# A change to a kernel

A Trainium2 kernel in raw Bass. Each change is traced through the code before it is run; then its result is given, and at the end why.

## The inputs

From the reference program:

~~~python
D_MODEL = 1024
BATCH = 1
SEQ = 1024
DEPTH = 2
DEC_BATCH = 8
DEC_SEQ = 8
PAST_LEN = 8192
PAGE_SIZE = 128
N_EVEN = (DEPTH + 1) // 2
N_ODD = DEPTH // 2
HEAD_DIM = 64
SB_HEADS = 8
SB_WIDTH = SB_HEADS * HEAD_DIM
SB_BLOCK = 128
SSM_WIDTH = D_MODEL // 2
SSM_GROUP = 16
SSM_GROUPS = SSM_WIDTH // SSM_GROUP
SSM_STATE = 64
DIL_PATTERNS = ((128, 1), (512, 4), (2048, 16))
DIL_HEADS = 4
DIL_WIDTH = DIL_HEADS * HEAD_DIM
DIL_BLOCK = 128
ML_HEADS = 4
ML_HEAD_DIM = 128
ML_WIDTH = ML_HEADS * ML_HEAD_DIM
ML_CHUNK = 64
D_FF = 4 * D_MODEL
ROPE_THETA = 10000.0
LN_EPS = 1e-5
DN_ALPHA = (2 * DEPTH) ** 0.25
DN_BETA = (8 * DEPTH) ** -0.25
EVEN_IN = 3 * SB_WIDTH + SSM_WIDTH
EVEN_OUT = SB_WIDTH + SSM_WIDTH
ODD_IN = 3 * len(DIL_PATTERNS) * DIL_WIDTH + 4 * ML_WIDTH + 2 * ML_HEADS
ODD_OUT = DIL_WIDTH + ML_WIDTH
kernel_name = "hybrid_sb_s5_dilated_mlstm_step"
~~~

The reference program's inputs, by name, type and shape:

~~~text
x_prompt: float32 [1, 1024, 1024]
x_sample: float32 [8, 8, 1024]
cache_sb_kv: float32 [1, 640, 128, 2, 8, 64]
state_ssm: float32 [1, 8, 2, 32, 64]
cache_dil0_kv: float32 [1, 8, 128, 2, 4, 64]
cache_dil1_kv: float32 [1, 8, 512, 2, 4, 64]
cache_dil2_kv: float32 [1, 8, 2048, 2, 4, 64]
state_mlstm_c: float32 [1, 8, 4, 128, 128]
state_mlstm_n: float32 [1, 8, 4, 128]
state_mlstm_m: float32 [1, 8, 4]
page_table: int32 [8, 64]
w_in_even: float32 [1, 1024, 2048]
w_out_even: float32 [1, 1024, 1024]
sb_bias: float32 [1, 8]
ssm_lambda_re: float32 [1, 32, 64]
ssm_lambda_im: float32 [1, 32, 64]
ssm_log_dt: float32 [1, 32]
ssm_b_re: float32 [1, 32, 64, 16]
ssm_b_im: float32 [1, 32, 64, 16]
ssm_c_re: float32 [1, 32, 16, 64]
ssm_c_im: float32 [1, 32, 16, 64]
ssm_d: float32 [1, 32, 16]
ssm_w_glu: float32 [1, 512, 512]
w_in_odd: float32 [1, 1024, 4360]
w_out_odd: float32 [1, 768, 1024]
mlstm_b_if: float32 [1, 2, 4]
ln_mix_g: float32 [2, 1024]
ln_mix_b: float32 [2, 1024]
ln_ffn_g: float32 [2, 1024]
ln_ffn_b: float32 [2, 1024]
ffn_w1: float32 [2, 1024, 4096]
ffn_w2: float32 [2, 4096, 1024]
~~~

## The kernel

This version passes the check below. Parts that the changes do not touch are left out, as marked.

~~~python
from contextlib import ExitStack
import numpy as np
import concourse.bass as bass
import concourse.mybir as mybir
F32 = mybir.dt.float32
I32 = mybir.dt.int32
F32R = mybir.dt.float32r
ALU = mybir.AluOpType
ACT = mybir.ActivationFunctionType
AX = mybir.AxisListType
P = 128
SEQ = 1024
DB, DS = 8, 8
NSMP = DB * DS
NT = SEQ + NSMP
D = 1024
KD = D // P
TT = 9
NTP = TT * P
N_SLICES = [(0, 512), (512, 512), (1024, NSMP)]
EPS = 1e-5
ALPHA = 4 ** 0.25
PAST = 8192
SBH, HD = 8, 64
PAGE, NPAGES = 128, 64
ZCAP = 40.0
# ... lines 27 to 32 stand in the diff
        self.ident = ctx.enter_context(nc.sbuf_tensor("ident", [P, P], F32))
        self.eps = ctx.enter_context(nc.sbuf_tensor("eps", [P, 1], F32))
        self.sems = []
        self.x = self.xT = None
# ... lines 37 to 43 stand in the diff
    def sem(self, name):
        self.sems.append(self.nc.alloc_semaphore(name))
        return self.sems[-1]
    def next_stage(self):
        self.nc.clear_and_free_semaphores(self.sems)
        self.sems = []
        self.nc.all_engine_barrier()
class Ahead:
    def __init__(self, K, name, shape, source, side="right"):
        self.K, self.source, self.ctx = K, source, ExitStack()
# ... lines 54 to 66 left out
    def __init__(self, eng, sem, base=0):
        self.eng, self.sem, self.n, self.base = eng, sem, 0, base
# ... lines 69 to 72 left out
def load_inputs(K):
    nc, io = K.nc, K.io
    loaded, const_set = K.sem("in_loaded"), K.sem("in_const")
    with nc.Block() as block:
        @block.sync
        def _(sp):
# ... lines 79 to 81 left out
            sp.dma_start(K.ident[:, :], io["c_ident"]).then_inc(loaded, 16)
# ... lines 83 to 87 left out
def norm_and_turn(K, tag, gain=None, bias=None, outs=None, parts=None, ahead=None):
# ... lines 89 to 91 left out
    with ExitStack() as ctx:
        sb = lambda name, shape: ctx.enter_context(nc.sbuf_tensor(f"{tag}_{name}", shape, F32))
        gb, pad, padded = sb("gb", [P, 2, D]), sb("pad", [P, NTP - NT]), K.sem(tag + "_pad")
        stats, agg, std, rstd = sb("stats", [P, TT, 2, 6]), sb("agg", [P, TT, 2]), sb("std", [P, TT]), sb("rstd", [P, TT])
        banks = [ctx.enter_context(nc.psum_tensor(f"{tag}_t{i}", [P, 4, P], F32)) for i in range(4)]
# ... lines 97 to 100 left out
        with nc.Block() as block:
# ... lines 102 to 114 left out
            def _(v):
# ... lines 116 to 123 left out
                def normalise(t):
# ... lines 125 to 127 left out
                    v.tensor_scalar(K.x[0:r, t, :], K.x[0:r, t, :], agg[0:r, t, 0:1], rstd[0:r, t:t + 1],
                                    ALU.subtract, ALU.mult).then_inc(centred, 1)
# ... lines 130 to 133 left out
                def copy_out(t):
                    r = rows_of(t)
                    if low is not None:
                        for h in range(2):
                            v.wait_ge(high, 2 * t + h + 1)
                            f, cols = slice(4 * h, 4 * h + 4), slice(t * P, t * P + r)
                            v.tensor_tensor(low[:, f, cols], banks[(2 * t + h) % 4][:, :, 0:r], high_part[:, f, cols].bitcast(F32), ALU.subtract).then_inc(copied[h], 1)
                        return
                    v.wait_ge(turned, 2 * t + 2)
                    v.tensor_copy(K.xT[:, 4:8, t * P:t * P + r], banks[(2 * t + 1) % 4][:, :, 0:r]).then_inc(copied[1], 1)
# ... lines 144 to 153 left out
            def _(g):
                if low is not None and high_part.shape[2] > NT:
                    g.memset(pad[:, :], 0.0).then_inc(padded, 1)
                    g.wait_ge(padded, 1)
                    for part in (high_part, low):
                        g.tensor_copy(part[:, :, NT:], pad[:, :].unsqueeze(1).to_broadcast([P, KD, NTP - NT])).then_inc(padded, 1)
# ... lines 160 to 167 left out
            def _(a):
                for t in range(TT + 1):
# ... lines 170 to 173 left out
                    if low is not None and t >= 1:
                        r = rows_of(t - 1)
                        for h in range(2):
                            u = 2 * (t - 1) + h
                            a.wait_ge(turned, u + 1)
                            a.activation(high_part[:, 4 * h:4 * h + 4, (t - 1) * P:(t - 1) * P + r], banks[u % 4][:, :, 0:r],
                                         ACT.Copy).then_inc(high, 1)
                    elif turn and t >= 1:
                        r = rows_of(t - 1)
                        a.wait_ge(turned, 2 * t - 1)
                        a.activation(K.xT[:, 0:4, (t - 1) * P:(t - 1) * P + r], banks[(2 * t - 2) % 4][:, :, 0:r],
                                     ACT.Copy).then_inc(copied[0], 1)
            @block.tensor
            def _(pe):
                if turn:
                    for t in range(TT):
# ... lines 190 to 192 left out
                        for h in range(2):
                            u = 2 * t + h
                            if u >= 4:
                                pe.wait_ge(copied[h], t - 1)
                            for c in range(4):
                                f = (4 * h + c) * P
# ... lines 199 to 204 stand in the diff
    flat = lambda ap: ap.rearrange("p a b -> p (a b)")
    with ExitStack() as ctx:
        sb = lambda name, shape, dt=F32: ctx.enter_context(nc.sbuf_tensor("pe_" + name, shape, dt))
        raw = [sb(f"raw{i}", [P, KD, HALF]) for i in range(2)]
        wH, wL = ([sb(f"{n}{i}", [P, KD, HALF], F32R) for i in range(2)] for n in ("wh", "wl"))
        kn = sb("kn", [P, 2, 512])
        banks = [ctx.enter_context(nc.psum_tensor(f"pe_b{i}", [P, 512], F32)) for i in range(8)]
# ... lines 212 to 215 left out
        SLABS = [(col + HALF * half, dst, half) for col, dst in ((512, T["kT"]), (1024, None), (0, T["qT"]), (1536, T["uT"]))
                 for half in range(2)]
        units = []
        for s, (_, dst, half) in enumerate(SLABS):
            if dst is None:
                units += [(s, "v", t, 0, HALF) for t in range(TT)]
# ... lines 222 to 228 stand in the diff
        nth = {u: (i % 2, i // 2 + 1) for i, u in enumerate(units)}
        k_units = [nth[u] for u in units if u[0] < 2]
        def high(a, s):
            a.wait_ge(w_loaded[s % 2], 16 * (s // 2 + 1))
            if s >= 2:
                a.wait_ge(done, last[s - 2])
            a.activation(flat(wH[s % 2][:, :, :]), flat(raw[s % 2][:, :, :]), ACT.Copy).then_inc(w_high, 1)
        def low(v, s):
            v.wait_ge(w_high, s + 1)
            v.tensor_tensor(flat(wL[s % 2][:, :, :]), flat(raw[s % 2][:, :, :]), flat(wH[s % 2][:, :, :]).bitcast(F32),
                            ALU.subtract).then_inc(w_low, 1)
        def copy(eng, which, run, split):
            split(eng, 0)
            split(eng, 1)
            for i, u in enumerate(units):
                s, kind, f, n0, nn = u
                if i == begin[s] + 3 and 1 <= s < NS - 1:
                    split(eng, s + 1)
# ... lines 247 to 253 stand in the diff
                    run(T["v"][0:rows_of(f), f, at:at + HALF], banks[i % 8][0:rows_of(f), 0:HALF])
                else:
                    if f >= 2:
                        eng.wait_ge(kn_stored[f % 2], 16 * (f // 2))
                    run(kn[0:rows_of(f), f % 2, :], banks[i % 8][0:rows_of(f), :])
        with nc.Block() as block:
            @block.sync
            def _(sp):
                def load(s):
                    if s >= 2:
                        sp.wait_ge(w_low, s - 1)
                    sp.dma_start(raw[s % 2][:, :, :], w_in[:, :, SLABS[s][0]:SLABS[s][0] + HALF]).then_inc(w_loaded[s % 2], 16)
                for s in range(5):
                    load(s)
                for t in range(TT):
# ... lines 269 to 273 left out
                    for kind, src in (("kn", kn[0:r, t % 2, :]), ("v", T["v"][0:r, t, :])):
# ... lines 275 to 279 left out
                        sp.dma_start(rows[:, 0 if kind == "kn" else 1, :], src).then_inc(
# ... lines 281 to 287 left out
            def _(a):
                copy(a, 0, lambda o, i: a.activation(o, i, ACT.Copy).then_inc(copied[0], 1), high)
# ... lines 290 to 293 left out
            def _(pe):
                for i, u in enumerate(units):
                    s, kind, f, n0, nn = u
# ... lines 297 to 315 left out
def stick_prompt(K, T, I, space):
    nc, io = K.nc, K.io
    units = [(h, qb) for h in range(SBH) for qb in [*range(0, SEQ // P, 2), *reversed(range(1, SEQ // P, 2))]]
    NU = len(units)
    with ExitStack() as ctx:
# ... lines 321 to 323 left out
        masks, bias, cap, ones = sb("masks", [P, 2, P]), sb("bias", [P, SBH]), sb("cap", [P, SBH]), sb("ones", [P, 1])
# ... lines 325 to 327 left out
        loaded, ones_set, logits, z_ready, log1p = (K.sem("sp_" + n) for n in ("ld", "ones", "lg", "z", "ln"))
# ... lines 329 to 460 left out
class SampleInputs:
    def __init__(self, K, ctx):
        self.K = K
# ... lines 464 to 471 left out
    def clear(self, v):
        v.memset(self.hmask[:, :, :], 0.0).then_inc(self.cleared, 1)
        v.memset(self.sel[:, :, :], 0.0).then_inc(self.cleared, 1)
# ... lines 475 to 498 left out
def stick_sample(K, T, I):
    nc, io = K.nc, K.io
    with ExitStack() as ctx:
# ... lines 502 to 509 left out
        cap, ones, carry0 = sb("cap", [P, 1]), sb("ones", [P, 1]), sb("carry0", [P, 4])
# ... lines 511 to 516 left out
        S = {n: K.sem("ss_" + n) for n in (
            "set", "qbd", "zn", "dve", "wn", "wnt", "wntc", "pvn", "newacc", "k_turned", "logits",
            "z_ready", "exp1", "log1p", "summed", "arg", "weights", "w_turned", "wT_ready", "pv_done", "om",
            "sel", "out", "znc", "ne1", "nln", "nsum")}
# ... lines 521 to 523 left out
        with nc.Block() as block:
# ... lines 525 to 697 left out
            def _(p):
                for g in range(NSTEP):
                    p.wait_ge(S["summed"], g + 1)
                    p.tensor_tensor(z[:, g % 3, :], z[:, g % 3, :], l[:, g % 3, :], ALU.subtract).then_inc(S["arg"], 1)
            @block.scalar
            def _(a):
                load_exp_and_ln(nc)
                flat = lambda t: t.rearrange("p a b -> p (a b)")
                def copy_keys(g, j):
# ... lines 707 to 709 left out
                    a.activation(kT[:, g % 2, :, j, :], turn_b[j][:, :, :], ACT.Copy).then_inc(k_copied[0], 1)
                def log_terms(g):
                    a.wait_ge(S["z_ready"], g + 1)
                    a.activation(l[:, g % 3, :], l[:, g % 3, :], ACT.Exp, bias=bias[:, :], scale=HD ** -0.5).then_inc(S["exp1"], 1)
                    a.wait_ge(S["exp1"], g + 1)
                    a.activation(l[:, g % 3, :], l[:, g % 3, :], ACT.Ln, bias=ones[:, :]).then_inc(S["log1p"], 1)
# ... lines 716 to 720 left out
                def copy_weights(g):
# ... lines 722 to 724 left out
                    a.activation(wT[:, g % 2, :], wb[:, 0:2 * PAGE], ACT.Copy).then_inc(S["wT_ready"], 1)
# ... lines 726 to 730 left out
                a.activation(flat(ln_[:, :, :]), flat(ln_[:, :, :]), ACT.Ln, bias=ones[:, :]).then_inc(S["nln"], 1)
# ... lines 732 to 744 left out
SG, SC, SS = 32, 16, 64
SJ = SG * SS // P
# ... lines 747 to 753 left out
LC = DS
NCH = SEQ // LC
NC = NCH + DB
QUARTER = 4
LAGS = [(0, 3), (3, 3), (6, 2)]
class SpaceInputs:
    def __init__(self, K, ctx):
        self.K = K
        sb = lambda name, shape: ctx.enter_context(K.nc.sbuf_tensor("s5i_" + name, shape, F32, side="right"))
        self.lam, self.ldt, self.ssm_d = sb("lam", [P, 2, SJ]), sb("ldt", [P, SJ]), sb("d", [P, 4])
        self.loaded = K.nc.alloc_semaphore("s5i_ld")
    LOADS = 5
    def load(self, sp):
        io, ld = self.K.io, self.loaded
        flat = lambda n: io[n][0].rearrange("g p -> (g p)").rearrange("(j p) -> p j", p=P)
        with self.K.nc.allow_non_contiguous_dma(reason="small"):
            sp.dma_start(self.lam[:, 0, :], flat("ssm_lambda_re"), allow_slow_non_contiguous=True).then_inc(ld, 16)
            sp.dma_start(self.lam[:, 1, :], flat("ssm_lambda_im"), allow_slow_non_contiguous=True).then_inc(ld, 16)
            for half in range(2):
                src = io["ssm_log_dt"][0].rearrange("(j a) -> a j", a=2)[half]
                sp.dma_start(self.ldt[half * SS:(half + 1) * SS, :], src.partition_broadcast(SS), allow_slow_non_contiguous=True).then_inc(ld, 16)
            sp.dma_start(self.ssm_d[:, :], io["ssm_d"][0].rearrange("(q g) c -> (g c) q", q=4), allow_slow_non_contiguous=True).then_inc(ld, 16)
def state_space(K, T, I):
    nc, io = K.nc, K.io
    uT = T["uT"]
    K.sems.append(I.loaded)
    with ExitStack() as ctx:
        sb = lambda name, shape, dt=F32: ctx.enter_context(nc.sbuf_tensor("s5_" + name, shape, dt))
        flat2 = lambda t: t.rearrange("p a b -> p (a b)")
        x_flat, y_flat = flat2(K.x[:, :, :]), flat2(K.xT[:, 4:8, :])
        cf, bn, bb, tmpb = sb("cf", [P, 24, SJ]), sb("bn", [P, 2, SJ, SC]), sb("bb", [P, 2, SJ, SC]), sb("tmpb", [P, SJ, SC])
        pw, cS, cpad = sb("pw", [P, 2, LC + 1, SJ]), sb("cS", [P, 2, SJ, SC]), sb("cpad", [P, 2, SJ, 2 * SC])
        bT, KT = sb("bT", [P, 2, LC, 4, P]), sb("KT", [P, LC, 4, P])
        CA, E = sb("CA", [P, 2, LC, SJ, 2 * SC]), sb("E", [P, 2, SJ, NCH])
# ... lines 788 to 792 left out
        outs = E[0:2 * DB, 0].rearrange("p j k -> p (j k)")[:, 0:SJ * P].rearrange("p (j s) -> p j s", j=SJ)
        pad = x_flat[:, 0:2 * LC * SJ * 2 * SC].rearrange("p (r t j c) -> p r t j c", r=2, t=LC, j=SJ)
        X = x_flat[:, 0:2 * SJ * NC].rearrange("p (r j k) -> p r j k", r=2, j=SJ)
        H = x_flat[:, 2 * SJ * NC:4 * SJ * NC].rearrange("p (r j k) -> p r j k", r=2, j=SJ)
        W = LC * SJ * SC
        wide = lambda a: a.rearrange("p (t j c) -> p t j c", t=LC, j=SJ)
        wa, wb_ = (E[:, q].rearrange("p j k -> p (j k)")[:, 0:W] for q in range(2))
        ca, cb = y_flat[:, 0:W], y_flat[:, W:2 * W]
        ea, eb, small = ring[:, 0, :], ring[:, 1, :], flat2(ring[:, :, :])
        G = y_flat[:, 2 * NT:2 * NT + 4 * QUARTER * NCH].rearrange("p (s r n) -> p s r n", s=2, r=2)
        banks = [ctx.enter_context(nc.psum_tensor(f"s5_b{i}", [P, 512], F32)) for i in range(8)]
        xb, kb, tb = banks[0:4], banks[4:6], banks[6:8]
        y_set = [banks[4:7], banks[0:3]]
        S = {n: K.sem("s5_" + n) for n in ("h0ld", "cld", "bld", "padz", "kz", "caz", "dt", "mag", "trig", "lrdt", "red", "own", "wr", "wi", "ones",
                                           "cturn", "cS", "hturn", "h0", "wturn", "bT", "kd", "KT", "xd", "xc", "cat", "ca",
                                           "Ea", "rin", "pin", "scan", "pback", "Hset", "Hn", "yd", "yc", "lastr", "fin", "fturn", "osem", "sto")}
        (dt, lrdt, mag, m8, den, rden, am1, t0, t1, t2, gr, gi) = (cf[:, k, :] for k in range(12))
        th, n_, red, ab, sn, cs_ = (cf[:, 12 + 2 * k:14 + 2 * k, :] for k in range(6))
        lr, li = I.lam[:, 0, :], I.lam[:, 1, :]
        halves = [(SS * a, slice(SC * a, SC * a + SC)) for a in range(2)]
        with nc.Block() as block:
            @block.sync
            def _(sp):
                sp.dma_start(h0n, io["state_ssm"][0].rearrange("b r g p -> (b r) (g p)").rearrange("q (j s) -> q j s", j=SJ)).then_inc(S["h0ld"], 16)
                with nc.allow_non_contiguous_dma(reason="small"):
# ... lines 818 to 820 left out
                    for r, n in enumerate(("ssm_b_re", "ssm_b_im")):
                        sp.dma_start(bn[:, r], io[n][0].rearrange("(j a) p c -> (a p) j c", a=2)).then_inc(S["bld"], 16)
                sp.wait_ge(S["osem"], 5)
                for r in range(2):
                    sp.dma_start(io["ssm_prompt"][0, 0, r].rearrange("g p -> (g p)").rearrange("(j p) -> j p", p=P), outp[:, r, :]).then_inc(S["sto"], 16)
                sp.dma_start(io["ssm_sample"][0].rearrange("b r g p -> (b r) (g p)").rearrange("q (j s) -> q j s", j=SJ), outs).then_inc(S["sto"], 16)
# ... lines 827 to 849 stand in the diff
                g_.memset(H[:, :, :, 0:1], 0.0).then_inc(S["Hset"], 1)
                g_.tensor_copy(H[:, 0, :, NCH:NC], h0[:, 0]).then_inc(S["Hset"], 1)
# ... lines 852 to 857 stand in the diff
                a.activation(mag, lrdt, ACT.Exp).then_inc(S["mag"], 1)
                a.activation(m8, lrdt, ACT.Exp, scale=float(LC)).then_inc(S["mag"], 1)
# ... lines 860 to 865 stand in the diff
                    for lo, cols in halves:
                        src = tb[r][lo:lo + SS, :].rearrange("p (j c) -> p j c", c=2 * SC)[:, :, cols]
                        for dst in (cS[lo:lo + SS, r], cpad[lo:lo + SS, r, :, cols]):
                            a.activation(dst, src, ACT.Copy, scale=1.0 if r == 0 else -1.0).then_inc(S["cS"], 1)
                a.wait_ge(S["hturn"], 1)
                src = kb[0][:, 0:2 * SJ * DB].rearrange("p (j b r) -> p r j b", b=DB, r=2)
                a.activation(h0[:, 0], src[:, 0], ACT.Copy).then_inc(S["h0"], 1)
# ... lines 873 to 878 stand in the diff
                    a.activation(bT[:, r, t].rearrange("p q s -> p (q s)"), xb[n % 4][:, :], ACT.Copy).then_inc(S["bT"], 1)
                a.wait_ge(S["kz"], 1)
                for h in range(2):
                    a.wait_ge(S["kd"], h + 1)
                    for jj in range(4):
                        lo = 2 * SC * jj
                        a.activation(KT[lo:lo + 2 * SC, 4 * h:4 * h + 4, :, lo:lo + 2 * SC].rearrange("p t q c -> p (t q) c"),
                                     kb[h][lo:lo + 2 * SC, :].rearrange("p (n c) -> p n c", c=2 * SC), ACT.Copy).then_inc(S["KT"], 1)
                for q in range(4):
                    a.wait_ge(S["xd"], q + 1)
                    for jj in range(4):
                        a.activation(X[:, :, 4 * q + jj, :], xb[jj][:, 0:2 * NC].rearrange("p (r k) -> p r k", r=2), ACT.Copy).then_inc(S["xc"], 1)
            @block.vector
            def _(v):
                own = S["own"]
                step = Chain(v, own)
                tt = lambda o, x, y, op: step(v.tensor_tensor(o, x, y, op))
                ts = lambda o, x, s1, s2, o1, o2=None: step(v.tensor_scalar(o, x, s1, s2, o1, o2) if o2 is not None else v.tensor_scalar(o, x, s1, None, o1))
                def beside(ins):
                    ins.then_inc(own, 1)
                    step.n += 1
                v.wait_ge(I.loaded, 16 * I.LOADS)
                v.wait_ge(S["dt"], 1)
                tt(lrdt, lr, dt, ALU.mult)
                v.sem_inc(S["lrdt"], 1)
# ... lines 904 to 915 left out
                v.sem_inc(S["red"], 1)
# ... lines 917 to 945 left out
                while m < LC:
# ... lines 947 to 951 left out
                    v.wait_ge(own, step.n)
# ... lines 953 to 955 left out
                v.sem_inc(S["ones"], 1)
                ap = lambda r: pw[:, r, 0:LC, :].unsqueeze(3).to_broadcast([P, LC, SJ, SC])
                ba = lambda r: bb[:, r].unsqueeze(1).to_broadcast([P, LC, SJ, SC])
                v.wait_ge(S["padz"], 2)
                for r, (x, y, op, sem) in enumerate(((0, 1, ALU.subtract, S["wr"]), (1, 0, ALU.add, S["wi"]))):
# ... lines 961 to 964 left out
                    v.sem_inc(sem, 1)
# ... lines 966 to 968 left out
                while m < NCH:
                    nj = min(SJ, QUARTER * NCH // m)
                    for j in range(0, SJ, nj):
# ... lines 972 to 974 left out
                        ta, tb_ = (q[:, 0:nj * m].rearrange("p (j m) -> p j m", j=nj) for q in (ea, eb))
                        beside(v.tensor_tensor(ta, er, lr_, ALU.mult))
                        tt(tb_, ei, li_, ALU.mult)
                        tt(E[:, 0, js, m:2 * m], ta, tb_, ALU.subtract)
                        beside(v.tensor_tensor(ta, er, li_, ALU.mult))
                        tt(tb_, ei, lr_, ALU.mult)
# ... lines 981 to 997 stand in the diff
                    js = slice(QUARTER * q, QUARTER * (q + 1))
                    er, ei = E[:, 0, js, :], E[:, 1, js, :]
                    xr, xi = X[:, 0, js, 0:NCH], X[:, 1, js, 0:NCH]
                    gr_, gi_ = (G[:, q % 2, r, :] for r in range(2))
                    v.wait_ge(S["xc"], 4 * q + 4)
                    beside(v.tensor_tensor(quarter(pa), xr, er, ALU.mult))
                    beside(v.tensor_tensor(quarter(pb), xi, ei, ALU.mult))
                    v.wait_ge(own, step.n)
                    beside(v.tensor_tensor(gr_, pa, pb, ALU.add))
                    beside(v.tensor_tensor(quarter(gi_), xi, er, ALU.mult))
                    v.wait_ge(own, step.n)
                    beside(v.tensor_tensor(quarter(pa), xr, ei, ALU.mult))
                    v.wait_ge(own, step.n)
                    tt(gi_, gi_, pa, ALU.subtract)
                    for r in range(2):
                        for jj in range(QUARTER):
                            row = G[:, q % 2, r, jj * NCH:(jj + 1) * NCH]
                            j = QUARTER * q + jj
                            beside(v.tensor_tensor_scan(row, m8[:, j:j + 1].to_broadcast([P, NCH]), row, 0.0, ALU.mult, ALU.add))
                    v.wait_ge(own, step.n)
                def back(q):
                    js = slice(QUARTER * q, QUARTER * (q + 1))
                    er, ei = E[:, 0, js, :], E[:, 1, js, :]
                    gr_, gi_ = (quarter(G[:, q % 2, r, :]) for r in range(2))
                    beside(v.tensor_tensor(quarter(pa), gr_, er, ALU.mult))
                    tt(quarter(pb), gi_, ei, ALU.mult)
                    v.wait_ge(S["Hset"], 3)
                    beside(v.tensor_tensor(H[:, 0, js, 1:NCH], quarter(pa)[:, :, 0:NCH - 1], quarter(pb)[:, :, 0:NCH - 1], ALU.subtract))
                    tt(last[:, 0, js].unsqueeze(2), quarter(pa)[:, :, NCH - 1:], quarter(pb)[:, :, NCH - 1:], ALU.subtract)
                    beside(v.tensor_tensor(quarter(pa), gr_, ei, ALU.mult))
                    tt(quarter(pb), gi_, er, ALU.mult)
                    beside(v.scalar_tensor_tensor(H[:, 1, js, 1:NCH], quarter(pa)[:, :, 0:NCH - 1], -1.0, quarter(pb)[:, :, 0:NCH - 1], ALU.mult, ALU.subtract))
# ... lines 1030 to 1039 stand in the diff
                    wide8 = lambda r: pw[:, r, LC, :].unsqueeze(2).to_broadcast([P, SJ, DB])
                    xs = lambda r: X[:, r, :, NCH:NC]
                    a_, b_ = tiny[:, 0], tiny[:, 1]
                    v.wait_ge(S["h0"], 3)
                    beside(v.tensor_tensor(a_, h0[:, 0], wide8(0), ALU.mult))
                    tt(b_, h0[:, 1], wide8(1), ALU.mult)
                    tt(a_, a_, b_, ALU.add)
                    tt(finals[:, :, :, 0], a_, xs(0), ALU.add)
                    beside(v.tensor_tensor(a_, h0[:, 0], wide8(1), ALU.mult))
                    tt(b_, h0[:, 1], wide8(0), ALU.mult)
# ... lines 1050 to 1065 stand in the diff
                    v.wait_ge(S["fturn"], 2 + q)
                    v.tensor_copy(outs[:, 4 * q:4 * q + 4, :], banks[3 if q % 2 else 7][0:2 * DB, :].rearrange("p (j s) -> p j s", j=4)).then_inc(S["osem"], 1)
            @block.tensor
            def _(pe):
                pe.wait_ge(S["cld"], 64)
                for r in range(2):
                    for q in range(4):
                        mm = pe.transpose(tb[r][:, q * P:(q + 1) * P], cn[:, r, q].rearrange("p a b -> p (a b)"), K.ident[:, :])
                    mm.then_inc(S["cturn"], 1)
# ... lines 1075 to 1077 left out
                mm.then_inc(S["hturn"], 1)
# ... lines 1079 to 1087 left out
                pe.wait_ge(S["cS"], 8)
                pe.wait_ge(S["h0"], 3)
                for h in range(2):
                    for t in range(4):
                        for q in range(4):
                            for r in range(2):
                                for jj in range(4):
                                    lo, at = 2 * SC * jj, (4 * t + q) * 2 * SC
# ... lines 1096 to 1102 stand in the diff
                        pe.wait_ge(S["xc"], 4 * q)
                    for r in range(2):
                        for s in range(LC):
                            for jj in range(4):
                                lo = 2 * SC * jj
                                mm = pe.matmul(xb[jj][:, r * NC:(r + 1) * NC], bT[lo:lo + 2 * SC, r, LC - 1 - s, q, :],
                                               tokens(q)[lo:lo + 2 * SC, s, :], start=(s == 0), stop=(s == LC - 1))
                    mm.then_inc(S["xd"], 1)
                def taps(q):
# ... lines 1112 to 1115 left out
                    pe.wait_ge(S["KT"], 8)
                    pe.wait_ge(S["cS"], 8)
                    for n, (t0, nt) in enumerate(LAGS):
                        for lag in range(t0 + nt):
                            t = max(lag, t0)
                            pe.matmul(y_set[q % 2][n][:, (t - t0) * NC:nt * NC], KT[:, lag, q, :], tokens(q)[:, t - lag:t0 + nt - lag, :],
# ... lines 1122 to 1128 stand in the diff
                                for jj in range(4):
                                    lo = 2 * SC * jj
                                    mm = pe.matmul(y_set[q % 2][n][lo:lo + 2 * SC, t * NC:(t + 1) * NC], CA[:, r, t0 + t, 4 * q + jj, :],
                                                   H[:, r, 4 * q + jj, :], start=False, stop=(t == nt - 1 and r == 1), skip_group_check=True)
                        mm.then_inc(S["yd"], 1)
                for q in range(4):
# ... lines 1135 to 1157 left out
def gate_and_project(K, T, ahead):
    nc, io = K.nc, K.io
    with ExitStack() as ctx:
        sb = lambda name, shape: ctx.enter_context(nc.sbuf_tensor("gp_" + name, shape, F32))
        wg, sq, y = sb("wg", [P, 4, 512]), sb("sq", [P, 4, NT]), sb("y", [P, 4, NT])
        banks = [ctx.enter_context(nc.psum_tensor(f"gp_b{i}", [P, 512], F32)) for i in range(8)]
        ld, xs, gd, sg, gs, done, fin = (K.sem("gp_" + n) for n in ("ld", "xs", "gd", "sg", "gs", "done", "fin"))
        units = [(f, n0, nn) for f in range(4) for n0, nn in N_SLICES]
        with nc.Block() as block:
# ... lines 1167 to 1171 left out
            def _(v):
# ... lines 1173 to 1178 left out
                for f in range(4):
                    v.wait_ge(sg, f + 1)
                    v.tensor_tensor(y[:, f, :], K.xT[:, 4 + f, :], sq[:, f, :], ALU.mult).then_inc(gd, 1)
                v.wait_ge(gd, 4)
                for i, (f, n0, nn) in enumerate(units):
                    v.wait_ge(gs, i + 1)
                    v.tensor_tensor(K.xT[:, 4 + f, n0:n0 + nn], y[:, f, n0:n0 + nn], sq[:, f, n0:n0 + nn], ALU.mult).then_inc(fin, 1)
            @block.scalar
            def _(a):
                for f in range(4):
                    a.wait_ge(xs, f + 1)
                    a.activation(sq[:, f, :], sq[:, f, :], ACT.Sigmoid, scale=float(GELU_B)).then_inc(sg, 1)
                a.wait_ge(gd, 4)
                for i, (f, n0, nn) in enumerate(units):
                    a.wait_ge(done, i + 1)
                    a.activation(sq[:, f, n0:n0 + nn], banks[i % 8][:, 0:nn], ACT.Sigmoid).then_inc(gs, 1)
# ... lines 1195 to 1205 left out
def project_and_norm(K, tag, weights, kt, reload, gain, bias, high_part, low, ahead):
    nc, io = K.nc, K.io
    LAG = 2
    with ExitStack() as ctx:
# ... lines 1210 to 1218 left out
        with nc.Block() as block:
# ... lines 1220 to 1258 left out
            def _(v):
                step = Chain(v, steps)
                def add(t):
# ... lines 1262 to 1264 left out
                    for c in range(2):
                        cols = slice(c * 512, (c + 1) * 512)
# ... lines 1267 to 1284 left out
                def split_low(t):
                    r = rows_of(t)
                    for h in range(2):
                        v.wait_ge(high, 2 * t + h + 1)
                        f, cols = slice(4 * h, 4 * h + 4), slice(t * P, t * P + r)
# ... lines 1290 to 1323 left out
THIRDS = [(0, 364), (364, 364), (728, 360)]
def feed_forward(K, tag, layer, xH, xL, first_w1):
# ... lines 1326 to 1332 left out
    with ExitStack() as ctx:
# ... lines 1334 to 1344 left out
        def steps(body, last):
            def run(eng):
                body(0, 0)
                with eng.Fori(0, NFC // 2 - 1) as i:
                    body(i, 1)
                    body(i, 2)
                body(NFC // 2 - 1, 1)
                if last:
                    last(NFC // 2 - 1, 2)
# ... lines 1354 to 1357 left out
        with nc.Block() as block:
# ... lines 1359 to 1412 left out
            def _(a):
# ... lines 1414 to 1422 left out
                def body(i, c):
                    if not first(i, c):
                        high_w2(i, c - 1, count(i, c, 32, 16))
                    for u in range(UP + 1):
                        if u < UP:
                            nn = THIRDS[u % 3][1]
# ... lines 1429 to 1489 left out
WINDOWS = ((128, 1), (512, 4), (2048, 16))
DILH = 4
# ... lines 1492 to 1498 left out
    step = tile_step(g)
    r, at = t * P // (SEQ // step), t * P % (SEQ // step)
    return slice(at * step + r, (at + P - 1) * step + r + 1, step)
def dilated_project(K, G, g, weights):
# ... lines 1503 to 1507 left out
    with ExitStack() as ctx:
# ... lines 1509 to 1511 left out
        qk_b = [ctx.enter_context(nc.psum_tensor(f"{tag}ps_q{i}", [P, 512], F32)) for i in range(2)]
# ... lines 1513 to 1531 left out
        with nc.Block() as block:
# ... lines 1533 to 1578 left out
            def _(v):
                v.wait_ge(ld, 16)
                for t in range(TT):
# ... lines 1582 to 1585 left out
                    halves = qk_b[t % 2][0:r, :].rearrange("p (h x) -> p h x", x=HD // 2)
                    for n, dst in ((0, a_), (1, b_)):
                        ins = v.tensor_tensor(dst[0:r, t % 2, :].rearrange("p (h x) -> p h x", x=HD // 2), halves,
# ... lines 1589 to 1621 left out
    before = [tile_tokens(g, t).start >= tile_step(g) for t in range(NTL)]
# ... lines 1623 to 1735 left out
def dilated_sample(K, G, g, ahead):
# ... lines 1737 to 1745 left out
    with ExitStack() as ctx:
# ... lines 1747 to 1759 left out
        ld, q_out, mult, red, pe1, dv, e_, lg, pe2, pc, pe3, oc, fin, pe0 = (
            K.sem(tag + n) for n in ("ld", "qo", "mu", "red", "pe1", "dv", "e", "lg", "pe2", "pc", "pe3", "oc", "fin", "pe0"))
        kl, ql = [K.sem(f"{tag}kl{i}") for i in range(3)], [K.sem(f"{tag}ql{i}") for i in range(2)]
        with nc.Block() as block:
# ... lines 1764 to 1826 left out
            def _(v):
# ... lines 1828 to 1835 left out
                wide = lambda x, n: x.unsqueeze(2).to_broadcast([NSMP, DILH, n])
# ... lines 1837 to 1869 left out
def dilated_combine(K, G):
    nc, io = K.nc, K.io
    oT, lse, cT = G["oT"], G["lseT"], G["cT"]
    with ExitStack() as ctx:
        sb = lambda name, shape: ctx.enter_context(nc.sbuf_tensor("dc_" + name, shape, F32))
        mx, sel, t = sb("mx", [DILH, NT]), sb("sel", [DILH, 2, P]), sb("t", [P, 512])
        banks = [ctx.enter_context(nc.psum_tensor(f"dc_b{i}", [P, 512], F32)) for i in range(6)]
        ld, dv, e_, wr, br, us = (K.sem("dc_" + n) for n in ("ld", "dv", "e", "wr", "br", "us"))
        units = [(pair, n0, nn) for pair in range(2) for n0, nn in N_SLICES]
# ... lines 1879 to 1920 left out
MH, MD = 4, 128
MW = MH * MD
# ... lines 1923 to 1925 left out
def mlstm_rows(K, G, weights):
    nc, io = K.nc, K.io
    w_in = io["w_in_odd"][0].rearrange("(k p) n -> p k n", p=P)
    Mrow, cols, wold = G["Mrow"], G["cols"], G["wold"]
    with ExitStack() as ctx:
        sb = lambda name, shape: ctx.enter_context(nc.sbuf_tensor("mr_" + name, shape, F32))
        wif, bif, selh = sb("wif", [P, KD, 32 + MH]), sb("bif", [MH, 2]), sb("selh", [MH, MH, P])
        reset, x, l, B, g_, d0 = (sb(n, [MH, NT]) for n in ("reset", "x", "l", "B", "g", "d0"))
        gs, before, end_m, ends, one, m_out, wo = (sb(n, [MH, NSMP]) for n in ("gs", "bf", "em", "ends", "one", "mo", "wo"))
        R = sb("R", [P, NT])
        banks = [ctx.enter_context(nc.psum_tensor(f"mr_b{i}", [P, 512], F32)) for i in range(8)]
# ... lines 1937 to 1941 left out
        with nc.Block() as block:
# ... lines 1943 to 1974 left out
            def _(v):
# ... lines 1976 to 2006 left out
                for n, (c0, c1, w) in enumerate(((0, NCK, P), (NCK, NE, DS))):
                    wide = lambda ap: ap[:, c0:c1].unsqueeze(2).to_broadcast([MH, c1 - c0, w])
# ... lines 2009 to 2013 left out
                for b in range(3):
                    nt = min(4, TT - 4 * b)
# ... lines 2016 to 2033 left out
def mlstm_project(K, G, first_slab):
# ... lines 2035 to 2037 left out
    SLABS = [("k", MC0 + MW), ("v", MC0 + 2 * MW), ("q", MC0), ("g", MC0 + 3 * MW + 2 * MH)]
    units = [(0, "k", f, n) for f in range(MH) for n in N_SLICES]
    units += [(1, "v", t, None) for t in range(TT)] + [(1, "kn", t, None) for t in range(TT)]
    units += [(2, "q", f, n) for f in range(MH) for n in N_SLICES] + [(3, "g", t, None) for t in range(TT)]
    which = [0 if u[1] == "g" or i % 2 == 0 else 1 for i, u in enumerate(units)]
# ... lines 2043 to 2045 left out
    with ExitStack() as ctx:
        slab = [first_slab.w, ctx.enter_context(nc.sbuf_tensor("mp_w1", [P, KD, MW], F32))]
        banks = [ctx.enter_context(nc.psum_tensor(f"mp_b{i}", [P, 512], F32)) for i in range(8)]
        w_loaded, done = [first_slab.ready, K.sem("mp_w1l")], K.sem("mp_done")
        copied, ones = [K.sem("mp_ca"), K.sem("mp_cv")], K.sem("mp_one")
        def target(i):
            s, kind, f, n = units[i]
            if n is not None:
                dst = mkT if kind == "k" else mqT
# ... lines 2055 to 2117 left out
def mlstm_prompt(K, G):
    nc, io = K.nc, K.io
    mqT, mkT, kn, ve, og, Mrow, cols, wold = (G[n] for n in ("mqT", "mkT", "kn", "ve", "og", "Mrow", "cols", "wold"))
    units = [(c, h) for c in range(NCK) for h in range(MH)]
# ... lines 2122 to 2249 left out
def mlstm_sample(K, G):
    nc, io = K.nc, K.io
    mqT, mkT, kn, ve, og, Mrow, cols, wold = (G[n] for n in ("mqT", "mkT", "kn", "ve", "og", "Mrow", "cols", "wold"))
# ... lines 2253 to 2406 left out
def program(nc, io):
    with ExitStack() as ctx:
        K = Kernel(nc, io, ctx)
        with ExitStack() as even:
            uT = even.enter_context(nc.sbuf_tensor("uT", [P, 4, NT], F32, side="right"))
# ... lines 2412 to 2414 left out
            with ExitStack() as attn:
                T = {"uT": uT}
                T["qTs"] = sample.enter_context(nc.sbuf_tensor("qTs", [P, 4, NSMP], F32, side="right"))
                T["kTs"] = sample.enter_context(nc.sbuf_tensor("kTs", [P, 4, NSMP], F32, side="right"))
                T["vs"] = sample.enter_context(nc.sbuf_tensor("vs", [NSMP, 512], F32, side="right"))
                for n in ("qT", "kT"):
                    T[n] = attn.enter_context(nc.sbuf_tensor(n, [P, 4, NT], F32, side="right"))
                T["v"] = attn.enter_context(nc.sbuf_tensor("v_sb", [P, TT, 512], F32, side="right"))
# ... lines 2423 to 2452 left out
        G = {}
        with ExitStack() as dil:
# ... lines 2455 to 2465 left out
            G["cT"] = odd.enter_context(nc.sbuf_tensor("cT", [P, 2, NT], F32, side="right"))
# ... lines 2467 to 2500 left out
    done = K.sem("kd")
# ... lines 2502 to 2523 left out
def constants():
# ... lines 2525 to 2538 left out
        step = tile_step(g)
# ... lines 2540 to 2545 left out
    own = [j <= i, (j <= i) & ((i - j) % (WINDOWS[2][1] // tile_step(2)) == 0)]
# ... lines 2547 to 2581 left out
    for name, shape in _OUTS:
# ... lines 2583 to 2586 left out
~~~

## The check

Each version is built for the chip and then run in the instruction-level simulator with its race detector on. The run must end, and the outputs must be finite and agree with the reference within bounds. A version can fail by a data race, a semaphore race, a deadlock, NaN or inf, wrong values, a read of memory that it has not written, or a refusal by the build. The simulator fills memory that was never written with NaN and refuses most reads of bytes that still belong to an earlier tile.

## Change 1, to the kernel above

~~~diff
--- before.py
+++ after.py
@@ -27,6 +27,8 @@
 NEG = -1e30
 def rows_of(t):
     return P if t < TT - 1 else NSMP
+def next_left(nc):
+    return (nc._sbuf_addr_for_side("left") + 31) // 32 * 32
 class Kernel:
     def __init__(self, nc, io, ctx):
         self.nc, self.io, self.ctx = nc, io, ctx
@@ -37,7 +39,7 @@
     def new_x(self, name, ctx):
         self.x = ctx.enter_context(self.nc.sbuf_tensor(name, [P, TT, D], F32))
     def new_xT(self, name, ctx):
-        self.xT_at = self.nc._sbuf_addr_for_side("left")
+        self.xT_at = next_left(self.nc)
         self.xT = ctx.enter_context(self.nc.sbuf_tensor(name, [P, KD, NT], F32))
     def high_xT(self, name):
         return self.nc.alloc_sbuf_tensor_at(name, [P, KD, NT], F32R, offset=self.xT_at)
@@ -199,6 +201,9 @@
                                 mm = pe.transpose(banks[u % 4][:, c, 0:r], K.x[0:r, t, f:f + P], K.ident[0:r, 0:r])
                             mm.then_inc(turned, 1)
 HALF = 256
+EIGHTHS = [(0, 368), (368, 360), (728, 360)]
+def by_chunk(uT, q):
+    return uT[:, q, :].rearrange("p (t k) -> p t k", t=DS)
 def project_even(K, T, xH, xL):
     nc, io = K.nc, K.io
     w_in = io["w_in_even"][0].rearrange("(k p) n -> p k n", p=P)
@@ -222,7 +227,7 @@
                 if half:
                     units += [(s, "kn", t, 0, 512) for t in range(TT)]
             else:
-                units += [(s, "T", f, n0, nn) for f in range(2) for n0, nn in N_SLICES]
+                units += [(s, "T", f, n0, nn) for f in range(2) for n0, nn in EIGHTHS]
         NS = len(SLABS)
         begin = {s: min(i for i, u in enumerate(units) if u[0] == s) for s in range(NS)}
         last = {s: max(i for i, u in enumerate(units) if u[0] == s) + 1 for s in range(NS)}
@@ -247,7 +252,10 @@
                 if i % 2 != which:
                     continue
                 eng.wait_ge(done, i + 1)
-                if kind == "T":
+                if kind == "T" and SLABS[s][1] is T["uT"]:
+                    run(by_chunk(T["uT"], 2 * SLABS[s][2] + f)[:, :, n0 // DS:(n0 + nn) // DS],
+                        banks[i % 8][:, 0:nn].rearrange("p (k t) -> p t k", t=DS))
+                elif kind == "T":
                     run(SLABS[s][1][:, 2 * SLABS[s][2] + f, n0:n0 + nn], banks[i % 8][:, 0:nn])
                 elif kind == "v":
                     at = HALF * SLABS[s][2]
@@ -827,23 +835,6 @@
                 sp.wait_ge(S["sto"], 48)
             @block.gpsimd
             def _(g_):
-                g_.memset(pad.rearrange("p r t j c -> p (r t j c)"), 0.0).then_inc(S["padz"], 1)
-                g_.memset(cpad[:, :, :, :].rearrange("p r j c -> p (r j c)"), 0.0).then_inc(S["padz"], 1)
-                g_.memset(KT[:, :, :, :].rearrange("p t q c -> p (t q c)"), 0.0).then_inc(S["kz"], 1)
-                g_.wait_ge(S["cturn"], 2)
-                g_.wait_ge(S["hturn"], 1)
-                g_.memset(CA[:, :, :, :, :].rearrange("p r t j c -> p (r t j c)"), 0.0).then_inc(S["caz"], 1)
-                g_.wait_ge(S["cS"], 8)
-                g_.wait_ge(S["ones"], 1)
-                ap = lambda r: pw[:, r, 1:LC + 1, :].unsqueeze(3).to_broadcast([P, LC, SJ, SC])
-                cc = lambda r: cS[:, r].unsqueeze(1).to_broadcast([P, LC, SJ, SC])
-                g_.tensor_tensor(wide(ca), cc(0), ap(1), ALU.mult).then_inc(S["cat"], 1)
-                g_.tensor_tensor(wide(cb), cc(1), ap(0), ALU.mult).then_inc(S["cat"], 1)
-                g_.wait_ge(S["cat"], 2)
-                g_.wait_ge(S["caz"], 1)
-                for lo, cols in halves:
-                    g_.tensor_tensor(CA[lo:lo + SS, 1, :, :, cols], wide(ca)[lo:lo + SS], wide(cb)[lo:lo + SS], ALU.subtract).then_inc(S["ca"], 1)
-                g_.wait_ge(S["ca"], 2)
                 g_.wait_ge(S["h0"], 3)
                 g_.wait_ge(S["wturn"], 16)
                 g_.wait_ge(S["kd"], 2)
@@ -852,6 +843,9 @@
                 g_.tensor_copy(H[:, 1, :, NCH:NC], h0[:, 1]).then_inc(S["Hset"], 1)
             @block.scalar
             def _(a):
+                def clear(dst, sem):
+                    zero = K.ident[:, 0:1].to_broadcast([P, dst.shape[1]])
+                    a.activation(dst, zero, ACT.Copy, scale=0.0).then_inc(sem, 1)
                 a.wait_ge(I.loaded, 16 * I.LOADS)
                 a.activation(dt, I.ldt[:, :], ACT.Exp).then_inc(S["dt"], 1)
                 a.wait_ge(S["lrdt"], 1)
@@ -860,6 +854,8 @@
                 a.wait_ge(S["red"], 1)
                 a.activation(sn, red, ACT.Sin).then_inc(S["trig"], 1)
                 a.activation(cs_, ab, ACT.Sin).then_inc(S["trig"], 1)
+                clear(pad.rearrange("p r t j c -> p (r t j c)"), S["padz"])
+                clear(cpad[:, :, :, :].rearrange("p r j c -> p (r j c)"), S["padz"])
                 a.wait_ge(S["padz"], 2)
                 for r in range(2):
                     a.wait_ge(S["cturn"], r + 1)
@@ -873,6 +869,8 @@
                 a.activation(h0[:, 1], src[:, 1], ACT.Copy, scale=-1.0).then_inc(S["h0"], 1)
                 a.wait_ge(S["h0"], 2)
                 a.sem_inc(S["h0"], 1)
+                clear(KT[:, :, :, :].rearrange("p t q c -> p (t q c)"), S["kz"])
+                clear(CA[:, :, :, :, :].rearrange("p r t j c -> p (r t j c)"), S["caz"])
                 for n in range(16):
                     r, t = n // LC, n % LC
                     a.wait_ge(S["wturn"], n + 1)
@@ -981,17 +979,19 @@
                         tt(E[:, 1, js, m:2 * m], ta, tb_, ALU.add)
                     m *= 2
                 v.sem_inc(S["Ea"], 1)
-                def real_part_of_ca():
+                def output_weights():
                     ap1 = lambda r: pw[:, r, 1:LC + 1, :].unsqueeze(3).to_broadcast([P, LC, SJ, SC])
                     cc = lambda r: cS[:, r].unsqueeze(1).to_broadcast([P, LC, SJ, SC])
                     v.wait_ge(S["cS"], 8)
                     v.wait_ge(S["caz"], 1)
-                    v.wait_ge(S["ca"], 2)
-                    beside(v.tensor_tensor(wide(ca), cc(0), ap1(0), ALU.mult))
-                    tt(wide(cb), cc(1), ap1(1), ALU.mult)
-                    for lo, cols in halves:
-                        v.tensor_tensor(CA[lo:lo + SS, 0, :, :, cols], wide(ca)[lo:lo + SS], wide(cb)[lo:lo + SS], ALU.add).then_inc(S["ca"], 1)
-                    v.wait_ge(S["ca"], 4)
+                    v.wait_ge(S["hturn"], 1)
+                    for r, op in enumerate((ALU.add, ALU.subtract)):
+                        beside(v.tensor_tensor(wide(ca), cc(0), ap1(r), ALU.mult))
+                        tt(wide(cb), cc(1), ap1(1 - r), ALU.mult)
+                        for lo, cols in halves:
+                            beside(v.tensor_tensor(CA[lo:lo + SS, r, :, :, cols], wide(ca)[lo:lo + SS], wide(cb)[lo:lo + SS], op))
+                        v.wait_ge(own, step.n)
+                    v.sem_inc(S["ca"], 1)
                 quarter = lambda a: a.rearrange("p (j k) -> p j k", j=QUARTER)
                 pa, pb = (ring[:, n, :] for n in range(2))
                 def forward(q):
@@ -1030,10 +1030,10 @@
                     tt(last[:, 1, js].unsqueeze(2), quarter(pa)[:, :, NCH - 1:], quarter(pb)[:, :, NCH - 1:], ALU.add)
                     v.sem_inc(S["Hn"], 1)
                 def keep(q):
-                    tok = lambda ap, t0, nt: ap.rearrange("p (k t) -> p t k", t=LC)[:, t0:t0 + nt, :]
+                    out = K.xT[:, 4 + q, :].rearrange("p (k t) -> p t k", t=LC)
                     for n, (t0, nt) in enumerate(LAGS):
                         v.wait_ge(S["yd"], 3 * q + n + 1)
-                        v.scalar_tensor_tensor(tok(K.xT[:, 4 + q, :], t0, nt), tok(uT[:, q, :], t0, nt), I.ssm_d[:, q:q + 1],
+                        v.scalar_tensor_tensor(out[:, t0:t0 + nt, :], by_chunk(uT, q)[:, t0:t0 + nt, :], I.ssm_d[:, q:q + 1],
                                                y_set[q % 2][n][:, 0:nt * NC].rearrange("p (t k) -> p t k", k=NC),
                                                ALU.mult, ALU.add).then_inc(S["yc"], 1)
                 def sample_finals():
@@ -1050,16 +1050,15 @@
                     tt(a_, a_, b_, ALU.subtract)
                     tt(finals[:, :, :, 1], a_, xs(1), ALU.add)
                     v.sem_inc(S["fin"], 1)
-                real_part_of_ca()
+                output_weights()
                 for q in range(4):
                     forward(q)
+                    if q >= 1:
+                        keep(q - 1)
                     back(q)
-                    if q == 2:
-                        keep(0)
                 v.sem_inc(S["lastr"], 1)
                 sample_finals()
-                for q in range(1, 4):
-                    keep(q)
+                keep(3)
                 v.wait_ge(S["fturn"], 1)
                 v.tensor_copy(outp[:, :, :], banks[7][0:SJ, 0:2 * P].rearrange("p (r s) -> p r s", r=2)).then_inc(S["osem"], 1)
                 for q in range(4):
@@ -1096,7 +1095,7 @@
                                     mm = pe.matmul(kb[h][lo:lo + 2 * SC, at:at + 2 * SC], pad[:, r, 4 * h + t, 4 * q + jj, :],
                                                    cpad[:, r, 4 * q + jj, :], start=(r == 0), stop=(r == 1))
                     mm.then_inc(S["kd"], 1)
-                tokens = lambda q: uT[:, q, :].rearrange("p (k t) -> p t k", t=LC)
+                tokens = lambda q: by_chunk(uT, q)
                 def states(q):
                     pe.wait_ge(S["bT"], 16)
                     if q >= 1:
@@ -1122,7 +1121,7 @@
                                       start=(lag == 0), stop=False, skip_group_check=True)
                 def outputs(q):
                     pe.wait_ge(S["Hn"], q + 1)
-                    pe.wait_ge(S["ca"], 4)
+                    pe.wait_ge(S["ca"], 1)
                     for n, (t0, nt) in enumerate(LAGS):
                         for t in range(nt):
                             for r in range(2):
~~~

### Trace

1. Hunks in diff order.
 - `next_left` rounds the left-side address up to 32; `new_xT` uses it for `xT_at`.
 - `EIGHTHS` and `by_chunk` are new; `uT` rows become (t k).
 - "T" units are cut by `EIGHTHS` instead of `N_SLICES`.
 - The `uT` copy reads a bank as (k t) and writes t-major.
 - GpSimd loses four memsets and the imaginary half of CA (`padz`, `kz`, `caz`, `cat`, `ca`).
 - ScalarE gains `clear` for pad, cpad, KT and CA.
 - VectorE gains `output_weights`, which computes both halves; `ca` now ends at 1.
 - `keep` reads `by_chunk(uT, q)`.
 - `keep(q - 1)` moves between `forward(q)` and `back(q)`; `keep(3)` stays after `sample_finals`.
 - PE: `tokens` is `by_chunk`, and `outputs` waits `ca` 1.

2. `next_left`. The rounding gives `high_xT` an offset that matches an allocation aligned to 32. The allocator's body is not printed. If the address is already aligned nothing changes, so no fault can be read from it.

3. Slices. `EIGHTHS` is 368+360+360 = 1088 = NT. Starts 0, 368, 728 over 8 are 0, 46, 91, and the end is 136 = NC (128+8). There are still three units per f, so `begin`, `last` and `nth` keep their counts. 368 fp32 fit a 512-column bank. The first trip writes chunks 0..45 and the last 91..135. Source and destination shapes are both [P, 8, 46] or [P, 8, 45]. Every token lands at (t, k), which is how `tokens` reads it. The matmul lines of that unit loop are left out.

4. Taps. `tokens(q)[:, t-lag:t0+nt-lag, :]` covers at most 3·136 = 408 columns, within a bank. `states` reads `[s, :]`, 136 contiguous values. `keep` reads `[t0:t0+nt, :]` against PSUM (t k). All three agree.

5. `clear`. The source is one column of `K.ident` broadcast along the free dimension, loaded in an earlier stage. The function is `ACT.Copy` with scale 0.0, and 0·1 = 0·0 = 0. Destination widths are 8192 (pad), 1024 (cpad), 4096 (KT) and 8192 (CA) elements. The destinations are SBUF, legal for ScalarE. Who reads first? VectorE waits `padz` 2 before it writes pad, ScalarE waits `padz` 2 before the cpad copies, then `kz` 1 before KT. `output_weights` waits `caz` 1. Each is closed by a named wait.

6. Removed waits: `cturn` 2 and `hturn` 1 before CA was cleared, so CA may hold the cn or h0n data (the aliasing lines are left out). ScalarE waits `cturn` r+1 for r=0,1, then `hturn` 1, and only then clears CA. Both waits still precede it. ca/cb in `y_flat` are now written by VectorE after `cS` 8 and `hturn` 1, which covers the same readers.

7. Does moving the clears cause a cycle? ScalarE clears pad after `red`, which VectorE raises before its `padz` wait. ScalarE then needs `cturn` and `hturn`, which depend on DMA loads. `wturn` depends on `wr`/`wi`, which need `padz` and not `caz`. No cycle appears here.

8. `output_weights`. For r=0: ca = cS0·ap1(0), cb = cS1·ap1(1), add. For r=1: ca = cS0·ap1(1), cb = cS1·ap1(0), subtract. These match the old formulas. `beside` bumps `step.n`, and `v.wait_ge(own, step.n)` ends each r, so ca is not rewritten under a reader. `sem_inc(S["ca"], 1)` follows that wait, and PE waits for exactly 1.

9. `y_flat` layout, since `keep` moved. It is `K.xT[:, 4:8, :]`, 4·1088 = 4352 elements. `G = y_flat[:, 2 * NT:2 * NT + 4 * QUARTER * NCH]` spans 2176..4223, split s=2, r=2, n=512. Slot 0 is 2176..3199 and slot 1 is 3200..4223. ca/cb cover 0..4095 and overlap G, but the wait on `own` in step 8 precedes `forward(0)`.

10. Run the VectorE loop.
 - q=0: forward, back.
 - q=1: `forward(1)` fills slot 1; `keep(0)` writes `K.xT[:, 4]`, 0..1087; back(1). Disjoint from G.
 - q=2: `forward(2)` fills slot 0; `keep(1)` writes 1088..2175. It ends just below G, so it is disjoint too.
 - q=3: `forward(3)` fills slot 1; `keep(2)` writes `K.xT[:, 6]`, 2176..3263. This covers slot 0 (dead after back(2)) and 3200..3263 of slot 1, which is live.

11. What are those 64 elements? In row 6 they are offsets 1024..1087, the sample chunks k=128..135. In G they are `G[:, 1, 0, 0:64]`: real part, j=12, chunks 0..63. `back(3)` then reads `gr_ = quarter(G[:, 3 % 2, 0, :])`. In the old order `keep(2)` came after `back(3)`, so the overlap was harmless.

12. Is the read ordered after the overwrite? The three `scalar_tensor_tensor` instructions in `keep` increment `yc`, not `own`. The first line of `back(3)` is `beside(v.tensor_tensor(quarter(pa), gr_, er, ALU.mult))` with no wait in front. No VectorE wait on `yc` lies between them. The Trainium skill's VectorE page says that the DRAIN does not make a same-engine read-after-write safe and that AWS's compiler treats one as needing a semaphore. So all three writes, which each touch 3200..3263 at their own t, are unordered with the read. Even if ordered, H for q=3 would be computed from y values and would be wrong.

13. Is there an earlier hang? `keep(q-1)` needs `yd` up to 3q, hence `outputs(q-1)`, which needs `Hn` q, raised by `back(q-1)` before `forward(q)`. `taps` for later q need `yc`, which now arrives no later than before. `states` waits on `xc`, which ScalarE supplies without VectorE's later work. The PE's final loop order is left out; nothing printed makes a cycle.

14. The GpSimd remainder waits `h0` 3, `wturn` 16 and `kd` 2 before writing H over pad. Those waits are intact.

15. Weighing. The clears, the layout and the weights hold. The certain fault is `keep(2)` overwriting live scan results in G before `back(3)`. The unordered write and read is met in the simulator at `back(3)`, before any output is compared, so a data race is forecast; wrong values would follow if the detector stayed silent.

Verdict before the run: it fails with a data race (chance of passing: 4 in 100).

### Result

The version failed with a data race.

~~~text
RaceCondition: Single-core race (core 0)
READ(xT0) without proper synchronization with prior op WRITE(xT0) which is DVE instruction #1468, but this READ is only synchronized with DVE instructions through #1467.
Prior Instruction I-23789 : DVE TensorScalarPtr wait:S[s5_yd]>=7 out=[dt.float32@xT0_set+6528:[[8704, 128], [1, 3], [8, 136]]] in=[dt.float32@uT_set+2176:[[4352, 128], [1, 408]], dt.float32@s5i_d_set+2:[[4, 128], [1, 1]], dt.float32@s5_b4_set:[[512, 128], [1, 408]]] op0=AluOpType.mult reverse0=False op1=AluOpType.add reverse1=False apply_transpose=False is_tensor_scalar_addr=False is_scalar_tensor_tensor=True is_tensor_tensor_scan=False negate_second_output=False  update:S[s5_yc]++1
Current Instruction I-23794 : DVE TensorTensor out=[dt.float32@s5_ring_set:[[1024, 128], [1, 512]]] in=[dt.float32@xT0_set+7552:[[8704, 128], [1, 512]], dt.float32@s5_E_set+1536:[[4096, 128], [1, 512]]] op=AluOpType.mult  update:S[s5_own]++1
~~~

## Trying a fix

Steps 11 and 12 found this: the prior write at offset 6528, waiting `s5_yd` 7, is `keep(2)`; the current read of 512 elements from 7552 (4352 + 3200) opens `back(3)`. The repair finishes `back(q)` before `keep(q - 1)`, which protects live values as well as order.

~~~diff
--- before.py
+++ after.py
@@ -1054,7 +1054,7 @@
                 for q in range(4):
                     forward(q)
+                    back(q)
                     if q >= 1:
                         keep(q - 1)
-                    back(q)
                 v.sem_inc(S["lastr"], 1)
                 sample_finals()
~~~

After `back(3)`, both slots of G are dead, so `keep(2)` can take row 6; `keep(0)` and `keep(1)` stay below G. `back(q)` needs no `yd` of `keep(q - 1)`, so moving it earlier adds no wait cycle. Residual risk lies in the left-out aliases: `keep(1)` and `keep(2)` now precede `sample_finals`, whose scratch would damage them if it lay in `y_flat`, and in faults beyond the first report. Chance of passing: 88 in 100.

The patched version passed the check.

The run confirms that with `back(q)` before `keep(q - 1)` the check passes; the doubt about `sample_finals` rested on left-out aliases, and the simulator found no fault there. The patched version was not run on a chip. The patch cures the overwrite. It gives up the placement of `keep(q - 1)` between `forward(q)` and `back(q)`, also for q=1 and q=2, where no overlap called for it. Giving slot 1 of `G` storage outside the rows that `keep(0)` to `keep(2)` write is another possible repair.

## Why change 1 failed

The case is decided by a lifetime rule in the code: slot 1 of `G` must hold its scan results until `back(3)` has read them. The same-engine rule of the VectorE page gives the message its form. Before the change `keep(1)` to `keep(3)` followed `back(3)`, and `keep(0)` wrote only below `G`.

A chip would be harmed too (not run): a wait alone would still leave y values where `back(3)` expects scan results, so H would be wrong.

The trace in hindsight. Steps 10 to 12 decided it, and they hold. Wrong values in H for q=3, which step 12 also named, come from the same overlap, and the patched version does not have it. Steps 2, 3, 6 and 13 touched left-out lines and said so. The patched version keeps `next_left`, the clears, the t-major layout and `output_weights`, so in the simulator the doubts of steps 2, 3 and 6 are settled. As to step 13, the failing run reached the first instruction of `back(3)`, so the waits of `keep(0)` to `keep(2)` had been met and no hang came first. It also keeps `keep(q - 1)` in the loop, now after `back(q)`.

To carry over. When a reordering moves a write ahead of a read in a buffer that doubles as scratch, compute both element ranges for every trip, and check which semaphore the moved write increments against what the next reader awaits.
